# A change to a kernel

A Trainium2 kernel in Tile. Each change is traced through the code before it is run; then its result is given, and at the end why.

## The inputs

From the reference program:

~~~python
D_MODEL = 1024
BATCH = 1
SEQ = 256
DEPTH = 1
D_RNN = 1024
RNN_BLOCKS = 16
RNN_BW = D_RNN // RNN_BLOCKS
CONV_W = 4
LRU_C = 8.0
N_HEADS = 16
N_KV = 4
HEAD_DIM = 64
GROUP = N_HEADS // N_KV
WINDOW = 128
BLOCK_Q = 128
Q_DIM = N_HEADS * HEAD_DIM
KV_DIM = N_KV * HEAD_DIM
N_EXPERTS = 32
TOP_K = 4
D_FF = 1024
SWIGLU_LIMIT = 7.0
SWIGLU_ALPHA = 1.702
MOE_BLOCK = 128
EPS = 1e-6
SPLITS = (D_RNN, D_RNN, Q_DIM, KV_DIM, KV_DIM, D_MODEL, D_MODEL)
D_IN = sum(SPLITS)
DEPTH_2 = 2
GRID_W = 64
CTX_LEN = 256
CONV_CH = 512
CONV_WIDTH = 31
N_HEADS_2 = 8
V_DIM = 2 * HEAD_DIM
QK_W = N_HEADS_2 * 2 * HEAD_DIM
ATTN_W = N_HEADS_2 * V_DIM
Q_BLOCK = 128
ROPE_BASE = 10000.0
POOL_CH = 512
POOL_WINDOWS = (2, 4, 8, 16)
POOL_GROUP = POOL_CH // len(POOL_WINDOWS)
N_BRANCH = 3
D_FF_2 = -(-(8 * D_MODEL) // (3 * 256)) * 256
N_MOD = 6
COL_A = 0
COL_Q = COL_A + 2 * CONV_CH
COL_K = COL_Q + QK_W
COL_V = COL_K + QK_W
COL_P = COL_V + ATTN_W
COL_G = COL_P + POOL_CH
def setup_inputs(seed=0):
    out = dict(first_inputs(seed))
    for name, value in second_inputs(seed + 1).items():
        if name != "x":
            out[name + "_2"] = value
    return out
def setup_inputs(seed=0):
    import zlib
    import numpy as np
    out = dict(_drawn_inputs(seed))
    spreads = {}
    factors = {'norm_post_ffn': 3.899,
     'rg_b_a': 8.0,
     'rg_b_x': 8.0,
     'attn_sinks': 4.13,
     'router_b': 3.161,
     'moe_b1': 7.95,
     'moe_b2': 8.0,
     'g_pre_mix_2': 6.784,
     'g_post_mix_2': 7.201,
     'b_gate_2': 8.0,
     'conv_b_2': 8.0,
     'conv_ln_g_2': 8.0,
     'conv_ln_b_2': 8.0,
     'lam_q1_2': 8.0,
     'lam_k1_2': 8.0,
     'lam_q2_2': 4.056,
     'lam_k2_2': 4.667,
     'subln_g_2': 8.0,
     'g_pre_ffn_2': 5.383,
     'g_post_ffn_2': 7.511}
    for name, (base, spread) in spreads.items():
        noise = np.random.default_rng([zlib.crc32(name.encode()), seed]).standard_normal(out[name].shape)
        drawn = base * np.exp(spread * noise) if base else spread * noise
        out[name] = __import__('jax').numpy.asarray(drawn.astype(out[name].dtype))
    for name, factor in factors.items():
        out[name] = (out[name] * factor).astype(out[name].dtype)
    return out
~~~

## The kernel

This version passes the check below. Parts that the changes do not touch are left out, as marked.

~~~python
import math
from contextlib import ExitStack
import numpy as np
import concourse.bass as bass
import concourse.tile as tile
from concourse import mybir
F32 = mybir.dt.float32
F32R = mybir.dt.float32r
BF16 = mybir.dt.bfloat16
I32 = mybir.dt.int32
U32 = mybir.dt.uint32
AF = mybir.ActivationFunctionType
OP = mybir.AluOpType
AX = mybir.AxisListType
PSUM = bass.MemoryType.PSUM
EPS = 1e-6
NE = 32
# ... lines 18 to 27 left out
NEG = 1e30
HEADS = 16
CONVW = 31
WINS = (2, 4, 8, 16)
RAW = 6
RATIO_C = 0.36
START_B = 4
# ... lines 35 to 41 stand in the diff
def _fm(w):
    k, n = w.shape
    kt = k // 128
    c = 2048 // kt
# ... lines 46 to 52 left out
def _consts():
    ident = np.eye(128, dtype=np.float32)
# ... lines 55 to 57 left out
    dist = (t[:, None] + 128 - np.arange(256)[None, :]).astype(np.float32)
    dist = np.where((dist >= 0) & (dist < 128), dist, np.float32(NEG)).astype(np.float32)
    dist = np.concatenate([dist, dist[:, 128:]], axis=1)
# ... lines 61 to 82 left out
    key = np.broadcast_to(np.float32(NE - 1) - np.arange(NE, dtype=np.float32), (128, NE))
# ... lines 84 to 91 left out
    return np.ascontiguousarray(np.concatenate(list(parts.values()), axis=1).astype(np.float32)), off
# ... lines 93 to 134 left out
    rows, rw = {}, []
# ... lines 136 to 148 left out
        return np.repeat(b.reshape(3, 4, 1, 512), 32, axis=2).reshape(3, 128, 512)
# ... lines 150 to 185 left out
    for _ in gen:
# ... lines 187 to 198 left out
def drive(main, side, ratio):
    acc = 0.0
    for w in main:
        acc += ratio * w
        while acc >= 1.0:
            acc -= 1.0
            if next(side, None) is None:
                acc = 0.0
                break
class _Path:
    def __init__(self, k, dense, score, side):
        self.k, self.dense, self.score, self.side = k, dense, score, side
        self.nd = self.ns = 0
        self.later, self.rate = [], 8
        self.ahead, self.slots, self.wins = [], [], []
# ... lines 214 to 216 left out
    def pss(self):
        self.ns += 1
        return self.k.bank(self.score[self.ns % len(self.score)])
    def put(self, i, f):
        while len(self.slots) <= i:
            self.slots.append([])
        self.slots[i].append(f)
    def tick(self, n=1):
        for _ in range(min(n, len(self.slots))):
            for f in self.slots.pop(0):
                f()
    def spread(self, n=None):
        for _ in range(len(self.later) if n is None else min(n, len(self.later))):
# ... lines 230 to 232 left out
        for _ in range(min(WIN, len(self.wins))):
# ... lines 234 to 237 left out
    def pool(self, name, bufs=1):
        return self.k.tc.tile_pool(name=name, bufs=bufs, side=self.side, reuse_waits="tile")
class _Kernel:
    def __init__(self, tc, ctx, A, cols, rows, dbg=None):
        self.tc, self.nc, self.A = tc, tc.nc, A
        self.V, self.S, self.G, self.T = tc.nc.vector, tc.nc.scalar, tc.nc.gpsimd, tc.nc.tensor
        self.coff, self.roff = cols, rows
        self.dbg = dbg
        self.px = _Path(self, ["a"], ["b"], "left")
        self.pc = _Path(self, ["c"], ["c"], "right")
# ... lines 248 to 250 left out
        self.dp = ctx.enter_context(tc.tile_pool(name="dram", bufs=1, space=bass.MemoryType.DRAM))
        self.pp = ctx.enter_context(tc.tile_pool(name="ps", bufs=1, space=PSUM))
# ... lines 253 to 260 left out
        self.ident = self.cst(self.cp, "ident")
# ... lines 262 to 278 left out
    def pst(self):
        return self.bank("t")
# ... lines 281 to 302 left out
    def fm(self, p, src, act, kt, use):
        raw = self.raw(p, src)
        nf = 8 // kt
        ps = None
        for half in range(2):
            wh, wl = self.split(p, raw[:, half * 1024:(half + 1) * 1024])
            for ft in range(nf):
# ... lines 310 to 313 left out
                for k in range(kt):
                    w = slice((ft * kt + k) * 128, (ft * kt + k) * 128 + 128)
                    ah, al = act(k)
# ... lines 317 to 324 left out
    def tm(self, p, src, act, kt, use):
        raw = self.raw(p, src)
        hv = []
        for k0 in range(0, kt, 4):
            n = min(4, kt - k0)
            hv.append(self.split(p, raw[:, k0 * 256:(k0 + n) * 256], n * 256))
        ps = p.psd().rearrange("p (a n) -> p a n", a=2)
        for t in range(2):
            for k in range(kt):
                wh, wl = hv[k // 4]
                w = slice((k % 4) * 256, (k % 4) * 256 + 256)
                ah, al = act(k)
                ah, al = ah[:, t * 128:(t + 1) * 128], al[:, t * 128:(t + 1) * 128]
# ... lines 338 to 344 left out
    def tm2(self, p, srcs, act, kt, use):
# ... lines 346 to 352 left out
        for t in range(2):
            ps = p.psd()
            for c in range(2):
                o = ps[:, c * 256:(c + 1) * 256]
                for k in range(kt):
                    wh, wl = hv[c * nh + k // 4]
                    w = slice((k % 4) * 256, (k % 4) * 256 + 256)
                    ah, al = act(k)
                    ah, al = ah[:, t * 128:(t + 1) * 128], al[:, t * 128:(t + 1) * 128]
                    self.T.matmul(o, ah, wh[:, w], start=(k == 0), stop=False)
                    self.T.matmul(o, al, wh[:, w], start=False, stop=False)
                    self.T.matmul(o, ah, wl[:, w], start=False, stop=(k == kt - 1))
            use(t, ps)
        p.spread(2 * p.rate)
    def silu_cols(self, pool, c, n, name):
        t = pool.tile([128, n], F32, name=name + "t")
        s = pool.tile([128, n], F32, name=name + "s")
        self.S.activation(t, c, AF.Tanh, scale=0.5)
        self.V.scalar_tensor_tensor(s, t, 1.0, c, op0=OP.add, op1=OP.mult)
        self.V.tensor_scalar(s, s, 0.5, None, op0=OP.mult)
        return s
    def mod_group(self, st, wsrc, bsrc, post, g, gd, colT, parts, tag="c"):
        ps = self.bank(tag)
        for k in range(8):
            raw = self.load(wsrc[k * 128:(k + 1) * 128, g * 2048:(g + 1) * 2048])
            for j in range(4):
                self.T.matmul(ps[32 * j:32 * j + 32, :], st[:, k, :], raw[:, 512 * j:512 * (j + 1)],
                              start=(k == 0), stop=(k == 7), tile_position=(0, 32 * j))
# ... lines 381 to 385 left out
        if g:
            h = slice(64 * g - 64, 64 * g)
            gg = self.modp.tile([128, 512], F32, name="gpost", tag="gpost")
# ... lines 389 to 394 stand in the diff
        for ct, r in zip(colT, parts):
            self.V.tensor_copy(ct[:, g * 16:(g + 1) * 16].rearrange("p (j b) -> p b j", j=4), pt[:, :, :, r])
        yield 1
    def gain_row(self, pool, gd, j0, r, tag="grow"):
        g = pool.tile([128, 2048 if tag == "raw" else 1024], F32, name="grow", tag=tag, bufs=RAW if tag == "raw" else 1)[:, 0:1024]
        for jj in range(2):
            p = 32 * (j0 + jj) + r
            self.nc.sync.dma_start(g[:, jj * 512:(jj + 1) * 512], gd[p:p + 1, :].to_broadcast([128, 512]))
# ... lines 403 to 407 left out
    def rstd_to(self, r, ss, n, width):
        q = self.V.tensor_scalar(r, ss, 1.0 / width, EPS, op0=OP.mult, op1=OP.add)
        self.G.tensor_tensor(r, r, self.pw.to_broadcast([128, n]), op=OP.pow)
        return q
    def row_ss(self, pool, x, ss):
        sq = pool.tile([128, 1024], BF16, name="nsq", tag="nf", bufs=2)
        for a in range(2):
            self.S.activation(sq, x[:, a, :], AF.Square, accum_out=ss[:, a:a + 1])
    def pin(self, ins):
        return self.tc.keep_in_program_order(ins)
    def transposed(self, pool, x, r, use, tiles=(0, 1)):
        for a in tiles:
            dg = pool.tile([128, 128], F32, name="dg", tag="dg", bufs=2)
            self.dg = self.V.tensor_scalar(dg, self.ident, r[:, a:a + 1], None, op0=OP.mult)
            for k in range(0, 8, 4):
                pt = self.pst().rearrange("p (k t) -> p k t", k=4)
                for kk in range(4):
                    self.T.matmul(pt[:, kk], x[:, a, (k + kk) * 128:(k + kk + 1) * 128], dg, start=True, stop=True)
                use(a, k, pt)
    def norm_fm(self, pool, x, r, Ac, Bc, hh, hl, turn=None):
        fs = []
        def use(a, k, ps):
            f = pool.tile([128, 4, 128], F32, name="nf", tag="nf", bufs=2 if turn is None else 4)
            for kk in range(4):
                i = k + kk
                q = self.S.activation(f[:, kk], ps[:, kk], AF.Identity, bias=Bc[:, i:i + 1], scale=Ac[:, i:i + 1])
                if turn is not None:
                    self.pin(q)
            fs.append((a, k, f))
            if turn is None:
                split()
        def split():
            a, k, f = fs.pop(0)
            t = slice(a * 128, (a + 1) * 128)
            pin = self.pin if turn is not None else lambda i: i
# ... lines 443 to 452 left out
    def res_part(self, pool, st, j, y, G, src, a, sl, x, acc=False):
# ... lines 454 to 467 left out
        for i, _ in tiles:
            self.sq = self.S.activation(jk, y[:, i, sl], AF.Square, accum_out=st[:, i, 1, j:j + 1])
            self.V.scalar_tensor_tensor(jv, y[:, i, sl], 2.0, x[:, i, sl], op0=OP.mult, op1=OP.mult,
                                        accum_out=st[:, i, 2, j:j + 1])
    def res_end(self, pool, st, nj, y, x, a, ss, nr):
        V = self.V
# ... lines 474 to 483 left out
        for h in range(2):
            sl = slice(h * 512, (h + 1) * 512)
# ... lines 486 to 489 left out
    def block1(self, x, hook):
        nc, tc, A, V, S, G, T = self.nc, self.tc, self.A, self.V, self.S, self.G, self.T
        p = self.px
        modT = self.modT
        with ExitStack() as es:
# ... lines 495 to 536 left out
            yah = sp.tile([128, 8, 256], F32R, name="yah")
            yal = sp.tile([128, 8, 256], F32R, name="yal")
            with ExitStack() as es1:
                rp = es1.enter_context(p.pool("b1r"))
                tp = es1.enter_context(p.pool("b1rt", 2))
                rg = rp.tile([128, 2, 8, 128], F32, name="rg")
                nc.sync.dma_start(rg, A["rg"].rearrange("g p (k j) -> p g k j", k=8))
                hr = rp.tile([128, 8, 256], F32, name="hr")
                self.dist = self.cst(rp, "dist")
                self.sink = self.row(rp, "sink")
                bv = self.row(rp, "b_v")
                kz = rp.tile([128, 4, 256], F32, name="kz")
                vt = rp.tile([128, 2, 256], F32, name="vt")
                def xr(ch):
                    def use(_, ps):
                        k0 = ch * 2
                        xp = tp.tile([128, 2, 259], F32, name="xp", tag="xp", bufs=1)
                        G.memset(xp[:, :, 0:3], 0.0)
                        xc = tp.tile([128, 2, 256], F32, name="xc", tag="xc", bufs=1)
                        for f in range(2):
                            k = k0 + f
                            S.activation(xp[:, f, 3:259], ps[:, f], AF.Identity, bias=self.col("b_xr", k))
                            V.tensor_scalar(xc[:, f], xp[:, f, 0:256], self.col("cw1", k), self.col("cb1", k),
                                            op0=OP.mult, op1=OP.add)
                            for j in range(1, 4):
                                V.scalar_tensor_tensor(xc[:, f], xp[:, f, j:j + 256], self.col("cw1", j * 8 + k),
                                                       xc[:, f], op0=OP.mult, op1=OP.add)
                        tr = tp.tile([128, 2, 256], F32, name="tr", tag="tr", bufs=1)
# ... lines 565 to 571 stand in the diff
                                T.matmul(pg[:, g], rg[:, g, k, :], xc[:, f], start=True, stop=True)
                            S.activation(tr[:, f], pg[:, 0], AF.Tanh, bias=hba[:, k:k + 1], scale=0.5)
# ... lines 574 to 588 stand in the diff
                        k = ch * 2
                        z = tp.tile([128, 2, 256], F32, name="gz", tag="gz", bufs=1)
                        u = tp.tile([128, 2, 256], F32, name="gu", tag="gu", bufs=1)
                        for f in range(2):
                            S.activation(z[:, f], ps[:, f], AF.Identity, bias=self.col("b_gr", k + f))
                        S.activation(u, z, AF.Square)
                        V.tensor_scalar(u, u, 0.044715, 1.0, op0=OP.mult, op1=OP.add)
                        G.tensor_mul(u, u, z)
                        S.activation(u, u, AF.Tanh, scale=0.7978845608028654)
                        V.scalar_tensor_tensor(u, u, 1.0, z, op0=OP.add, op1=OP.mult)
                        V.scalar_tensor_tensor(u, u, 0.5, hr[:, k:k + 2, :], op0=OP.mult, op1=OP.mult)
                        S.activation(yrh[:, k:k + 2, :], u, AF.Copy)
                        V.tensor_sub(yrl[:, k:k + 2, :], u, yrh[:, k:k + 2, :].bitcast(F32))
                    self.fm(p, wi[4 + ch], act, 8, use)
                def kk(ch):
                    def use(_, ps):
                        for f in range(2):
                            kv = ch * 2 + f
                            S.activation(kz[:, kv, :], ps[:, f], AF.Identity, bias=self.col("b_k", kv))
                    self.fm(p, wi[12 + ch], act, 8, use)
                def vv():
                    self.tm(p, A["w_v1"][0], act, 8,
                            lambda ps: V.tensor_add(vt, ps, bv[:, None, :].to_broadcast([128, 2, 256])))
                def qq(ch):
                    def use(_, ps):
                        for f in range(2):
# ... lines 615 to 626 stand in the diff
            ml = mp.tile([128, 8, 256], F32R, name="ml")
            mix = sp.tile([128, 2, 1024], F32, name="mix", tag="yrh")
            st = mp.tile([128, 2, 3, 3], F32, name="rst")
            wo = A["w_o1"]
            for ch in range(4):
# ... lines 632 to 634 left out
                def gate(b):
                    def use(_, ps):
                        t = tp.tile([128, 2, 256], F32, name="tg", tag="tg")
                        for f in range(2):
                            S.activation(t[:, f], ps[:, f], AF.Tanh, bias=b[:, k + f:k + f + 1], scale=0.5)
                        ta.append(t)
                    return use
                def first(_, ps):
                    V.scalar_tensor_tensor(m, ta[0], 1.0, ps, op0=OP.add, op1=OP.mult)
                def second(_, ps):
                    V.scalar_tensor_tensor(ta[1], ta[1], 1.0, ps, op0=OP.add, op1=OP.mult)
                    V.tensor_add(m, m, ta[1])
                    S.activation(mh[:, k:k + 2, :], m, AF.Copy, scale=0.5)
# ... lines 648 to 655 left out
                self.fm(p, wo[4 + ch], _kt(yah, yal), 8, second)
                yield 1
            hook()
            g1 = self.gain_row(mp, self.modg, 0, 0)
            for ch in range(2):
                self.tm(p, A["w_out1"][ch], _kt(mh, ml), 8,
                        lambda ps, ch=ch: self.res_part(mp, st, ch, mix, g1, ps, None, slice(ch * 256, ch * 256 + 256), x))
                yield 1
            def last(a, ps):
                self.res_part(mp, st, 2, mix, g1, ps, a, slice(512, 1024), x)
                self.res_end(mp, st, 3, mix, x, a, self.ssx, self.nrx)
            self.tm2(p, [A["w_out1"][2], A["w_out1"][3]], _kt(mh, ml), 8, last)
            yield 2
        self.dump("x1", x)
    def heads1(self, at, f, qf, kz, vt, yah, yal):
# ... lines 671 to 718 stand in the diff
        p = self.px
        with ExitStack() as es:
            sp = es.enter_context(p.pool("moe"))
            A2 = sp.tile([128, 8], F32, name="A2")
            B2 = modT[:, 24:32]
            V.scalar_tensor_tensor(A2, modT[:, 32:40], 1.0, self.col("npf"), op0=OP.add, op1=OP.mult)
            b1 = sp.tile([128, 512], F32, name="b1")
            nc.sync.dma_start(b1, A["b1"])
            xn = sp.tile([128, 2, 1024], F32, name="xn2")
            acc = sp.tile([128, 2, 1024], F32, name="acc")
            posm = sp.tile([128, 2, NE], F32, name="posm")
            gate = sp.tile([128, 2, NE], F32, name="gate")
            cnt = sp.tile([128, NE], F32, name="cnt")
            iota = self.cst(sp, "iota")
            Sq = sp.tile([128, 4, NE], F32, name="Sq")
            idf = sp.tile([128, NE], F32, name="idf")
            ids = sp.tile([128, NE], I32, name="ids")
            base = sp.tile([128, NE], F32, name="base")
# ... lines 737 to 751 stand in the diff
                rk = self.cst(rp, "rank")
                rb = self.row(rp, "rb")
# ... lines 754 to 767 stand in the diff
                    V.max(v8, lg[:, a])
                    V.max_index(i8, v8, lg[:, a])
                    V.tensor_copy(f8, i8)
                    oh = rp.tile([128, 4, NE], F32, name="oh", tag="oh", bufs=2)
                    V.tensor_tensor(oh, iota[:, None, 0:NE].to_broadcast([128, 4, NE]),
                                    f8[:, 0:4, None].to_broadcast([128, 4, NE]), op=OP.is_equal)
# ... lines 774 to 799 stand in the diff
                T.matmul(pr[:, 0, 0:NE], rk[:, 36:37].to_broadcast([128, 128]), S4, start=True, stop=True)
                T.matmul(pr[:, 1, 0:NE], kcol[:, 2:3].to_broadcast([128, 128]), S4, start=True, stop=True)
                V.tensor_copy(idf, pr[:, 0, 0:NE])
# ... lines 803 to 808 stand in the diff
                    V.tensor_scalar(nm, v8[:, 0:1], -1.0, None, op0=OP.mult)
                    S.activation(v8[:, 0:4], v8[:, 0:4], AF.Exp, bias=nm, accum_out=sm)
                    V.reciprocal(sm, sm)
                    V.tensor_scalar(v8[:, 0:4], v8[:, 0:4], sm, None, op0=OP.mult)
                    V.tensor_tensor(oh, oh, v8[:, 0:4, None].to_broadcast([128, 4, NE]), op=OP.mult)
                    V.reduce_sum(gate[:, a], oh.rearrange("p j e -> p e j"), axis=AX.X)
                pt = self.pst().rearrange("p (i t) -> p i t", i=2)
                for a in range(2):
                    T.transpose(pt[0:NE, 0, a * 128:(a + 1) * 128], gate[:, a, :], self.ident)
                    T.transpose(pt[0:NE, 1, a * 128:(a + 1) * 128], posm[:, a, :], self.ident)
                V.tensor_copy(gT, pt[0:NE, 0])
                pT = rp.tile([NE, 256], F32, name="pT")
                V.tensor_copy(pT, pt[0:NE, 1])
                pr = self.pst().rearrange("p (a n) -> p a n", a=4)
                for a in range(2):
                    for i in range(2):
                        T.matmul(pr[:, 2 * i + a, 0:NE], (gT, pT)[i][:, a * 128:(a + 1) * 128], S4[0:NE], start=True, stop=True)
                V.tensor_copy(gate, pr[:, 0:2, 0:NE])
                V.tensor_copy(posm, pr[:, 2:4, 0:NE])
# ... lines 828 to 830 left out
            for i, c in enumerate((0, BLK)):
                V.tensor_scalar(ov[:, i], cnt, float(c), None, op0=OP.is_gt)
            nb = sp.tile([128, 1], F32, name="nb")
            V.reduce_sum(nb, ov, axis=AX.XY)
# ... lines 835 to 866 left out
    def moe_rest(self, x, g2):
        nc, tc, A, V, S, G, T = self.nc, self.tc, self.A, self.V, self.S, self.G, self.T
        xn, acc, posm, gate, rem, iota, b1, A2, B2, nbi, idf, base = self.moe_state
        p = self.px
        with self.moe_ctx as es:
# ... lines 872 to 874 left out
            with tc.For_i(0, n, 1):
# ... lines 876 to 882 left out
                one = tp.tile([128, NE], F32, name="oone")
                V.tensor_scalar(one, iota[:, 0:NE], ef, None, op0=OP.is_equal)
                tmp = tp.tile([128, 6, NE], F32, name="otmp")
# ... lines 886 to 917 left out
        V, S, T = self.V, self.S, self.T
# ... lines 919 to 929 left out
        pt = self.pst()[:, 0:256].rearrange("p (a n) -> p a n", a=2)
# ... lines 931 to 961 left out
    def experts(self, tp, rawp, es, rs, xg, b1, sel, ct, acc, mid=None, first=None):
        V, S, T, A = self.V, self.S, self.T, self.A
        n = len(es)
        parts = []
        for i, (_, o, m) in enumerate(rs):
# ... lines 967 to 972 left out
        for hf in range(2):
# ... lines 974 to 994 left out
            pt = self.pst()
# ... lines 996 to 1001 left out
        py = [self.bank("b") for _ in range(2)]
# ... lines 1003 to 1028 left out
    def layer(self, p, l, x, mod, own, end=None):
        nc, tc, A, V, S, G, T = self.nc, self.tc, self.A, self.V, self.S, self.G, self.T
# ... lines 1031 to 1034 left out
        with ExitStack() as es:
            sp = es.enter_context(p.pool(nm))
            lam2 = sp.tile([128, 2], F32, name="lam2")
            with p.pool(nm + "lam") as lp:
# ... lines 1039 to 1042 left out
                V.reduce_sum(lam2, lamt, axis=AX.X)
            S.activation(lam2, lam2, AF.Exp)
# ... lines 1045 to 1062 left out
            with ExitStack() as es2:
                hp = es2.enter_context(p.pool(nm + "h"))
                hh = hp.tile([128, 8, 256], F32R, name="hh2")
                hl = hp.tile([128, 8, 256], F32R, name="hl2")
                with p.pool(nm + "n") as np_:
# ... lines 1068 to 1074 stand in the diff
                    if l == 1:
                        self.holds = [(self.dg, self.sq)] * HOLD
                yield 1
                def end1(a, y):
                    if not own and a == 0:
                        self.res_end(sp, st, 3, y, x, a, ss, nr)
                y, xs = yield from self.mixer(c, _kt(hh, hl), sp, mod["g"], r, st, x, end1)
            tp = es.enter_context(p.pool(nm + "t"))
            if own:
                xs = tp.tile([128, 2, 1024], F32, name="xc2")
                nc.gpsimd.dma_start(xs, x)
                for a in range(2):
                    self.res_end(tp, st, 3, y, xs, a, None, None)
                self.row_ss(tp, xs, ss)
# ... lines 1089 to 1093 left out
            with ExitStack() as es2:
# ... lines 1095 to 1097 left out
                with p.pool(nm + "m") as np_:
                    if own:
                        self.norm_fm(np_, xs, nr, Ax[:, 1], mT[:, 24:32], hh, hl)
                    else:
                        self.norm_fm(np_, xs, nr, Ax[:, 1], mT[:, 24:32], hh, hl,
# ... lines 1103 to 1115 left out
    def ctx_kv(self, p, l, x, mod):
        A, V, S = self.A, self.V, self.S
        wi = A["w_in2"][l]
        mT = mod["T"][1]
        with p.pool(f"kv{l}") as hp:
# ... lines 1121 to 1124 left out
            with p.pool(f"kvn{l}") as np_:
                xs = np_.tile([128, 2, 1024], F32, name="xc3")
# ... lines 1127 to 1146 left out
        A, V, S, T = self.A, self.V, self.S, self.T
# ... lines 1148 to 1154 left out
                    al = hp.tile([128, 2, 256], F32R, name="al", tag="al", bufs=5)
# ... lines 1156 to 1172 left out
                    def use(ps):
                        d = y[:, :, ci * 256:(ci + 1) * 256]
                        if kg == 0:
                            S.activation(d, ps, AF.Copy)
                        elif kg == 1:
                            V.tensor_add(d, d, ps)
                        else:
                            self.res_part(hp, st, ci, y, g, ps, None, slice(ci * 256, ci * 256 + 256), xr, True)
# ... lines 1181 to 1192 left out
        V, T, G = self.V, self.T, self.G
        ps = self.pst()[:, 0:256]
        T.matmul(ps, self.rot, z, start=True, stop=True)
# ... lines 1196 to 1200 left out
        nc, tc, A, V, S, G, T = self.nc, self.tc, self.A, self.V, self.S, self.G, self.T
# ... lines 1202 to 1218 left out
                def use(_, ps):
                    t = tp.tile([128, 2, 256], F32, name="tg", tag="tg", bufs=bufs)
                    for f in range(2):
                        i = j * 8 + ch * 2 + f
                        S.activation(t[:, f], ps[:, f], AF.Tanh, bias=hbg[:, i:i + 1], scale=0.5)
                    ta[ch] = t
# ... lines 1225 to 1228 left out
                kv = sp.tile([128, 4 * nb, 512], F32, name="kv", tag="my")
# ... lines 1230 to 1375 left out
        V, S, T = self.V, self.S, self.T
# ... lines 1377 to 1382 left out
        def scores(b):
            if b == 0:
                start()
            rd = s["rd"]
            m = tp.tile([128, 2], F32, name="m2", tag="m2")
            d = tp.tile([128, 2], F32, name="d2", tag="d2")
            e = [tp.tile([128, nk], F32, name=f"p2{i}", tag=f"p2{i}") for i in range(2)]
            if nk == 256:
                ps = p.pss().rearrange("p (i t) -> p i t", i=2)
                for i in range(2):
                    T.matmul(ps[:, i], q[:, i, b * 128:(b + 1) * 128], kT, start=True, stop=True)
                V.tensor_reduce(m, ps, axis=AX.X, op=OP.max, negate=True)
                src = [ps[:, 0], ps[:, 1]]
            else:
                src = []
                for i in range(2):
                    src.append(p.pss())
                    h = slice(64 * i, 64 * i + 64)
                    T.matmul(src[i], q[h, b * 128:(b + 1) * 128], kT[h], start=True, stop=True, tile_position=(64 * i, 0))
                for i in range(2):
                    V.tensor_reduce(m[:, i:i + 1], src[i], axis=AX.X, op=OP.max, negate=True)
            for i in range(2):
                S.activation(e[i], src[i], AF.Exp, bias=m[:, i:i + 1], accum_out=d[:, i:i + 1])
            V.reciprocal(rd[:, b], d)
            V.tensor_scalar(m[:, 0:1], rd[:, b, 1:2], d[:, 0:1], nlam, op0=OP.mult, op1=OP.mult)
            V.scalar_tensor_tensor(e[0], e[1], m[:, 0:1], e[0], op0=OP.mult, op1=OP.add)
            s["e", b] = e[0]
        def turned(b):
            pt = self.pst()
            e = s["e", b]
            for j in range(nkt):
                T.transpose(pt[:, j * 128:(j + 1) * 128], e[:, j * 128:(j + 1) * 128], self.ident)
            s["a", b] = tp.tile([128, nk], F32, name="aT2", tag="aT2")
            S.activation(s["a", b], pt[:, 0:nk], AF.Copy)
        def values(b):
            if b == 0:
                s["po"] = self.pst()
            po, aT = s["po"], s["a", b]
            for j in range(nkt):
                T.matmul(po[:, b * 128:(b + 1) * 128], aT[:, j * 128:(j + 1) * 128], v[:, j, f * 128:(f + 1) * 128],
                         start=(j == 0), stop=(j == nkt - 1))
            if b == 0:
                return
            rd, ss = s["rd"], s["ss"]
            sq = tp.tile([128, 128], BF16, name="sq2", tag="sq2", bufs=1)
            for b in range(2):
                S.activation(sq, po[:, b * 128:(b + 1) * 128], AF.Square, scale=rd[:, b, 0:1], accum_out=ss[:, b:b + 1])
            r = self.rstd(tp, ss, 2, 128, "r2")
            V.tensor_mul(r, r, rd[:, :, 0])
            s["o"] = tp.tile([128, 2, 128], F32, name="o2", tag="o2", bufs=2)
            for b in range(2):
                S.activation(s["o"][:, b], po[:, b * 128:(b + 1) * 128], AF.Copy, scale=r[:, b:b + 1])
# ... lines 1435 to 1440 left out
    def conv2(self, c, i, act, w, cp, tp, gp=None):
        A, V, S, G = self.A, self.V, self.S, self.G
# ... lines 1443 to 1467 left out
        V, S, T = self.V, self.S, self.T
        l, p, hln = c["l"], c["p"], c["hln"]
        p.spread()
        one = cp.tile([128, 1], F32, name="ones2")
        V.memset(one, 1.0 / 512)
        ones = one.to_broadcast([128, 128])
        ps = p.pss()[:, 0:256]
# ... lines 1475 to 1478 left out
        ps = p.pss()[:, 0:256]
# ... lines 1480 to 1484 left out
        S.activation(r, ps, AF.Sqrt, bias=self.eps)
# ... lines 1486 to 1497 left out
    def pool2(self, c, act, cp, tp=None):
        nc, A, V, S, G, T = self.nc, self.A, self.V, self.S, self.G, self.T
# ... lines 1500 to 1513 left out
        for i in range(2):
            def use(_, ps, i=i):
                p0 = cp.tile([128, 2, 272], F32, name="pp", tag="pp", bufs=2)
                G.memset(p0[:, :, 0:8], 0.0)
                G.memset(p0[:, :, 264:272], 0.0)
                S.activation(p0[:, :, 8:264], ps, AF.Copy)
                for f in range(2):
                    g = i * 2 + f
                    w = WINS[g]
                    d = cp.tile([128, 256], F32, name="pd", tag="pd", bufs=4)
                    ds.append(d)
                    st = dict(r=p0[:, f], n=272, s=1)
                    def add(st=st):
                        r2 = cp.tile([128, 272], F32, name="pr", tag="pr", bufs=2)
                        st["n"] -= st["s"]
                        n, s = st["n"], st["s"]
                        self.pin(G.tensor_add(r2[:, 0:n], st["r"][:, 0:n], st["r"][:, s:s + n]))
                        st["r"], st["s"] = r2, s * 2
                    def mean(st=st, d=d, g=g, o=8 - w // 2, f=f):
                        self.pin(G.tensor_mul(d, st["r"][:, o:o + 256], ci[:, g]))
                        fs[g] = lambda: V.tensor_sub(d, d, p0[:, f, 8:264])
                    s = 1
                    while s < w:
                        p.wins.append(add)
                        s *= 2
                    p.wins.append(mean)
# ... lines 1540 to 1548 left out
    def mods(self, st, l, w, gd, T, parts, gs=(0, 1, 2)):
        for g in gs:
            yield from self.mod_group(st, w, self.A["bmod"][l], self.A["post"][l], g, gd, T, parts)
    def run(self, out):
        nc, A, V = self.nc, self.A, self.V
# ... lines 1554 to 1562 left out
        V.tensor_copy(st1, s1[:, :, None].to_broadcast([128, 8, 32]))
        st2 = cp.tile([128, 8, 32], F32, name="st2")
        s2 = self.silu_cols(cp, self.col("c2"), 8, "s2")
        V.tensor_copy(st2[:, :, 0:16], s2[:, :, None].to_broadcast([128, 8, 16]))
        s3 = self.silu_cols(cp, self.col("cc2"), 8, "s3")
        V.tensor_copy(st2[:, :, 16:32], s3[:, :, None].to_broadcast([128, 8, 16]))
        mods = []
        for l in range(2):
            mods.append(dict(g=dp.tile([128, 512], F32, name=f"mg{l}"),
# ... lines 1572 to 1576 left out
        with self.px.pool("modp", 1) as self.modp:
# ... lines 1578 to 1580 left out
                yield from mod_steps(0)
            side = side_a()
            xcd = dp.tile([128, 2, 1024], F32, name="xcd")
            cside = _Steps(self.layer(self.pc, 0, ctx, mods[0], True, end=xcd), CTX_STEPS - REST)
# ... lines 1585 to 1591 stand in the diff
        cside.limit = CTX_STEPS
        self.prefetch(self.pc, [A["w_f2b"][0][i] for i in range(4 - REST, 4)])
        self.prefetch(self.px, [A["w_in2"][0][ch] for ch in PRE_C])
        self.moe_rest(x, g2)
        drain(cside)
        def side_c():
            yield from mod_steps(1)
            yield from self.ctx_kv(self.pc, 1, xcd, mods[1])
        with self.px.pool("modp2", 1) as self.modp:
            side = side_c()
            main = self.layer(self.px, 0, x, mods[0], False)
# ... lines 1603 to 1605 left out
            drive(main, side, RATIO_C)
            drain(side)
        self.px.score = ["b", "c"]
        drain(self.layer(self.px, 1, x, mods[1], False, end=out.rearrange("o (a p) d -> p (o a) d", p=128)))
# ... lines 1610 to 1623 left out
~~~

## The check

Each version is built for the chip and then run in the instruction-level simulator with its race detector on. The run must end, and the outputs must be finite and agree with the reference within bounds. A version can fail by a data race, a semaphore race, a deadlock, NaN or inf, wrong values, a read of memory that it has not written, or a refusal by the build. The simulator fills memory that was never written with NaN and refuses most reads of bytes that still belong to an earlier tile. Tile gives a tile its slot at its first write; tiles of one tag take their slots in the order in which the code first writes them, while other ready work may be reordered; a deadlock over slots is found when the kernel is built.

## Change 1, to the kernel above

~~~diff
--- before.py
+++ after.py
@@ -35,7 +35,12 @@
 PRE_C = (8,)
 HOLD = 4
 WIN = 2
+MY = False
+RATIO_A = 1.2
+XTRA = 0
 NJ = (2, 1)
+XR = (1, 2)
+Q1 = ((0, 2, 3), (1, 4, 5))
 PINT = False
 CTX_STEPS = 78
 REST = 4
@@ -389,6 +394,8 @@
             self.nc.sync.dma_start(gg[h], post[h])
             self.V.tensor_mul(gg[h], gg[h], dst[h])
             self.nc.gpsimd.dma_start(gd[h], gg[h])
+        if MY:
+            yield 1
         pt = self.pst().rearrange("p (b j r) -> p b j r", b=4, j=4)
         for i in range(4):
             self.T.transpose(pt[:, i].rearrange("p j r -> p (j r)"), dst[:, i * 128:(i + 1) * 128], self.ident)
@@ -565,7 +572,7 @@
                         ti = tp.tile([128, 2, 256], F32, name="ti", tag="ti", bufs=1)
                         al = tp.tile([128, 2, 256], F32, name="al", tag="al", bufs=1)
                         th = tp.tile([128, 2, 256], F32, name="th", tag="th", bufs=1)
-                        for f in range(2):
+                        def gates(f):
                             k = k0 + f
                             pg = self.pst().rearrange("p (g t) -> p g t", g=2)
                             for g in range(2):
@@ -574,15 +581,19 @@
                             S.activation(ti[:, f], pg[:, 1], AF.Tanh, bias=hbx[:, k:k + 1], scale=0.5)
                             S.activation(al[:, f], tr[:, f], AF.Exp, bias=n4[:, k:k + 1], scale=n4[:, k:k + 1])
                             S.activation(th[:, f], tr[:, f], AF.Tanh, bias=p4[:, k:k + 1], scale=p4[:, k:k + 1])
-                        V.tensor_scalar(tr, th, 1.0, None, op0=OP.add)
-                        V.reciprocal(tr, tr)
-                        G.tensor_mul(th, th, tr)
-                        S.activation(th, th, AF.Sqrt, scale=0.5)
-                        G.memset(th[:, :, 0:1], 0.5)
-                        V.scalar_tensor_tensor(ti, ti, 1.0, xc, op0=OP.add, op1=OP.mult)
-                        G.tensor_mul(ti, ti, th)
-                        for f in range(2):
-                            V.tensor_tensor_scan(hr[:, k0 + f, :], al[:, f], ti[:, f], 0.0, OP.mult, OP.add)
+                        def scan():
+                            V.tensor_scalar(tr, th, 1.0, None, op0=OP.add)
+                            V.reciprocal(tr, tr)
+                            G.tensor_mul(th, th, tr)
+                            S.activation(th, th, AF.Sqrt, scale=0.5)
+                            G.memset(th[:, :, 0:1], 0.5)
+                            V.scalar_tensor_tensor(ti, ti, 1.0, xc, op0=OP.add, op1=OP.mult)
+                            G.tensor_mul(ti, ti, th)
+                            for f in range(2):
+                                V.tensor_tensor_scan(hr[:, k0 + f, :], al[:, f], ti[:, f], 0.0, OP.mult, OP.add)
+                        p.put(XR[0], lambda: gates(0))
+                        p.put(XR[1], lambda: gates(1))
+                        p.put(XR[1], scan)
                     self.fm(p, wi[ch], act, 8, use)
                 def gr(ch):
                     def use(_, ps):
@@ -615,12 +626,15 @@
                             k = ch * 2 + f
                             qf = tp.tile([128, 256], F32, name="qf", tag="qf")
                             V.tensor_scalar(qf, ps[:, f], self.col("b_q", k), 0.125, op0=OP.add, op1=OP.mult)
-                            self.heads1(tp, k, qf, kz, vt, yah, yal)
+                            for i, g in zip(Q1[f], self.heads1(tp, k, qf, kz, vt, yah, yal)):
+                                p.put(i, g)
                     self.fm(p, wi[8 + ch], act, 8, use)
                 for f, a in ((kk, 0), (xr, 0), (kk, 1), (xr, 1), (vv, None), (xr, 2), (qq, 0), (xr, 3), (qq, 1),
                              (gr, 0), (qq, 2), (gr, 1), (qq, 3), (gr, 2), (gr, 3)):
                     f() if a is None else f(a)
                     yield 1
+                while p.slots:
+                    p.tick()
             mp = es.enter_context(p.pool("b1m"))
             tp = es.enter_context(p.pool("b1mt", 2))
             mh = mp.tile([128, 8, 256], F32R, name="mh")
@@ -671,48 +685,55 @@
         V, S, T, G = self.V, self.S, self.T, self.G
         kv = f // 2
         s = at.tile([128, 2, 384], F32, name="s1", tag="s1")
-        ps2 = [self.px.pss() for _ in range(2)]
-        for o, q, n in ((0, 128, 256), (256, 0, 128)):
+        sl = (slice(0, 256), slice(256, 384))
+        d = at.tile([128, 2, 2], F32, name="d1", tag="d1")
+        pTs = []
+        def scores():
+            ps2 = [self.px.pss() for _ in range(2)]
+            for o, q, n in ((0, 128, 256), (256, 0, 128)):
+                for hb, ps in enumerate(ps2):
+                    r = slice(64 * hb, 64 * hb + 64)
+                    T.matmul(ps[:, o:o + n], qf[r, q:q + 128], kz[r, kv, 0:n], start=True, stop=True, tile_position=(64 * hb, 0))
             for hb, ps in enumerate(ps2):
-                r = slice(64 * hb, 64 * hb + 64)
-                T.matmul(ps[:, o:o + n], qf[r, q:q + 128], kz[r, kv, 0:n], start=True, stop=True, tile_position=(64 * hb, 0))
-        for hb, ps in enumerate(ps2):
-            h = 2 * f + hb
-            V.scalar_tensor_tensor(s[:, hb], self.dist, -(2.0 ** (-8.0 * (h + 1) / HEADS)), ps[:, 0:384],
-                                   op0=OP.mult, op1=OP.add)
-        m = at.tile([128, 2, 2], F32, name="m1", tag="m1")
-        V.reduce_max(m[:, 0], s[:, :, 0:256], axis=AX.X)
-        V.reduce_max(m[:, 1], s[:, :, 256:384], axis=AX.X)
-        sk = self.sink[:, None, 2 * f:2 * f + 2].to_broadcast([128, 2, 2])
-        V.tensor_tensor(m, m, sk, op=OP.max)
-        V.tensor_scalar(m, m, -1.0, None, op0=OP.mult)
-        d = at.tile([128, 2, 2], F32, name="d1", tag="d1")
-        ek = at.tile([128, 2, 2], F32, name="ek1", tag="ek1")
-        V.tensor_add(ek, m, sk)
-        S.activation(ek, ek, AF.Exp)
-        sl = (slice(0, 256), slice(256, 384))
-        for b in range(2):
+                h = 2 * f + hb
+                V.scalar_tensor_tensor(s[:, hb], self.dist, -(2.0 ** (-8.0 * (h + 1) / HEADS)), ps[:, 0:384],
+                                       op0=OP.mult, op1=OP.add)
+            m = at.tile([128, 2, 2], F32, name="m1", tag="m1")
+            V.reduce_max(m[:, 0], s[:, :, 0:256], axis=AX.X)
+            V.reduce_max(m[:, 1], s[:, :, 256:384], axis=AX.X)
+            sk = self.sink[:, None, 2 * f:2 * f + 2].to_broadcast([128, 2, 2])
+            V.tensor_tensor(m, m, sk, op=OP.max)
+            V.tensor_scalar(m, m, -1.0, None, op0=OP.mult)
+            ek = at.tile([128, 2, 2], F32, name="ek1", tag="ek1")
+            V.tensor_add(ek, m, sk)
+            S.activation(ek, ek, AF.Exp)
+            for b in range(2):
+                for hb in range(2):
+                    S.activation(s[:, hb, sl[b]], s[:, hb, sl[b]], AF.Exp, bias=m[:, b, hb:hb + 1],
+                                 accum_out=d[:, b, hb:hb + 1])
+            V.tensor_add(d, d, ek)
+            V.reciprocal(d, d)
+        def turned():
             for hb in range(2):
-                S.activation(s[:, hb, sl[b]], s[:, hb, sl[b]], AF.Exp, bias=m[:, b, hb:hb + 1],
-                             accum_out=d[:, b, hb:hb + 1])
-        V.tensor_add(d, d, ek)
-        V.reciprocal(d, d)
-        py = self.pst()
-        for hb in range(2):
-            pt = self.pst()
-            for b in range(2):
-                V.tensor_scalar(s[:, hb, sl[b]], s[:, hb, sl[b]], d[:, b, hb:hb + 1], None, op0=OP.mult)
-            for i in range(3):
-                T.transpose(pt[:, i * 128:(i + 1) * 128], s[:, hb, i * 128:(i + 1) * 128], self.ident)
-            pT = at.tile([128, 384], F32, name="pT1", tag="pT1")
-            S.activation(pT, pt[:, 0:384], AF.Copy)
-            o = py[hb * 64:(hb + 1) * 64]
-            vs = slice(kv * 64, (kv + 1) * 64)
-            T.matmul(o[:, 0:128], vt[:, 0, vs], pT[:, 256:384], start=True, stop=True, tile_position=(0, hb * 64))
-            T.matmul(o[:, 128:256], vt[:, 0, vs], pT[:, 0:128], start=True, stop=False, tile_position=(0, hb * 64))
-            T.matmul(o[:, 128:256], vt[:, 1, vs], pT[:, 128:256], start=False, stop=True, tile_position=(0, hb * 64))
-        S.activation(yah[:, f, :], py[:, 0:256], AF.Copy)
-        V.tensor_sub(yal[:, f, :], py[:, 0:256], yah[:, f, :].bitcast(F32))
+                pt = self.pst()
+                for b in range(2):
+                    V.tensor_scalar(s[:, hb, sl[b]], s[:, hb, sl[b]], d[:, b, hb:hb + 1], None, op0=OP.mult)
+                for i in range(3):
+                    T.transpose(pt[:, i * 128:(i + 1) * 128], s[:, hb, i * 128:(i + 1) * 128], self.ident)
+                pT = at.tile([128, 384], F32, name="pT1", tag="pT1")
+                S.activation(pT, pt[:, 0:384], AF.Copy)
+                pTs.append(pT)
+        def values():
+            py = self.pst()
+            for hb, pT in enumerate(pTs):
+                o = py[hb * 64:(hb + 1) * 64]
+                vs = slice(kv * 64, (kv + 1) * 64)
+                T.matmul(o[:, 0:128], vt[:, 0, vs], pT[:, 256:384], start=True, stop=True, tile_position=(0, hb * 64))
+                T.matmul(o[:, 128:256], vt[:, 0, vs], pT[:, 0:128], start=True, stop=False, tile_position=(0, hb * 64))
+                T.matmul(o[:, 128:256], vt[:, 1, vs], pT[:, 128:256], start=False, stop=True, tile_position=(0, hb * 64))
+            S.activation(yah[:, f, :], py[:, 0:256], AF.Copy)
+            V.tensor_sub(yal[:, f, :], py[:, 0:256], yah[:, f, :].bitcast(F32))
+        return scores, turned, values
     def moe(self, x):
         nc, tc, A, V, S, G, T = self.nc, self.tc, self.A, self.V, self.S, self.G, self.T
         modT = self.modT
@@ -737,15 +758,6 @@
             gT = sp.tile([NE, 256], F32, name="gT")
             with p.pool("rt") as rp:
                 r = self.nrx
-                hT = rp.tile([128, 8, 256], F32, name="hT")
-                def use(a, k, ps):
-                    for kk in range(4):
-                        i = k + kk
-                        S.activation(hT[:, i, a * 128:(a + 1) * 128], ps[:, kk], AF.Identity, bias=B2[:, i:i + 1],
-                                     scale=A2[:, i:i + 1])
-                self.transposed(rp, x, r, use)
-                for a in range(2):
-                    V.tensor_scalar(xn[:, a], x[:, a], r[:, a:a + 1], None, op0=OP.mult)
                 rw = rp.tile([128, 8, NE], F32, name="rw")
                 nc.sync.dma_start(rw, A["rw"].rearrange("p (k e) -> p k e", k=8))
                 low = self.cst(rp, "lower")
@@ -754,14 +766,25 @@
                 lg = rp.tile([128, 2, NE], F32, name="lg")
                 mask = rp.tile([128, 2, NE], F32, name="mask")
                 one = rp.tile([128, 1], F32, name="ones")
-                V.memset(one, 1.0)
+                G.memset(one, 1.0)
                 ones = one.to_broadcast([128, 128])
+                ps = self.pst()
+                for k in range(8):
+                    T.matmul(ps[:, 0:NE], B2[:, k:k + 1].to_broadcast([128, 128]), rw[:, k, :], start=(k == 0), stop=(k == 7))
+                V.tensor_add(rb, ps[:, 0:NE], rb)
+                G.tensor_tensor(rw, rw, A2[:, :, None].to_broadcast([128, 8, NE]), op=OP.mult)
+                xT = rp.tile([128, 8, 256], F32, name="xT")
                 tops = []
                 for a in range(2):
+                    for k in range(0, 8, 4):
+                        pt = self.pst().rearrange("p (k t) -> p k t", k=4)
+                        for kk in range(4):
+                            T.transpose(pt[:, kk], x[:, a, (k + kk) * 128:(k + kk + 1) * 128], self.ident)
+                        S.activation(xT[:, k:k + 4, a * 128:(a + 1) * 128], pt, AF.Copy)
                     ps = p.pss()
                     for k in range(8):
-                        T.matmul(ps[:, 0:NE], hT[:, k, a * 128:(a + 1) * 128], rw[:, k, :], start=(k == 0), stop=(k == 7))
-                    V.tensor_add(lg[:, a], ps[:, 0:NE], rb)
+                        T.matmul(ps[:, 0:NE], xT[:, k, a * 128:(a + 1) * 128], rw[:, k, :], start=(k == 0), stop=(k == 7))
+                    V.scalar_tensor_tensor(lg[:, a], ps[:, 0:NE], r[:, a:a + 1], rb, op0=OP.mult, op1=OP.add)
                     v8 = rp.tile([128, 8], F32, name="v8", tag="v8", bufs=2)
                     i8 = rp.tile([128, 8], U32, name="i8", tag="i8")
                     f8 = rp.tile([128, 8], F32, name="f8", tag="f8")
@@ -774,26 +797,24 @@
                     V.reduce_sum(mask[:, a], oh.rearrange("p j e -> p e j"), axis=AX.X)
                     tops.append((v8, oh))
                 pc = self.pst().rearrange("p (a n) -> p a n", a=4)
+                T.matmul(pc[:, 2, 0:NE], ones, mask[:, 0], start=True, stop=False)
+                T.matmul(pc[:, 2, 0:NE], ones, mask[:, 1], start=False, stop=True)
                 T.matmul(pc[:, 0, 0:NE], low, mask[:, 0], start=True, stop=True)
                 T.matmul(pc[:, 1, 0:NE], low, mask[:, 1], start=True, stop=False)
                 T.matmul(pc[:, 1, 0:NE], ones, mask[:, 0], start=False, stop=True)
-                T.matmul(pc[:, 2, 0:NE], ones, mask[:, 0], start=True, stop=False)
-                T.matmul(pc[:, 2, 0:NE], ones, mask[:, 1], start=False, stop=True)
                 V.tensor_copy(cnt, pc[:, 2, 0:NE])
-                V.scalar_tensor_tensor(posm, pc[:, 0:2, 0:NE], 1.0, mask, op0=OP.add, op1=OP.mult)
-                V.tensor_scalar(posm, posm, -1.0, None, op0=OP.add)
                 key = rp.tile([128, NE], F32, name="key")
                 tmp = rp.tile([128, NE], F32, name="ktmp")
                 kcol = rp.tile([128, 3], F32, name="kcol")
                 V.scalar_tensor_tensor(key, cnt, float(NE), rk[:, 37:69], op0=OP.mult, op1=OP.add)
-                V.tensor_mul(tmp, key, rk[:, 0:32])
-                V.reduce_sum(kcol[:, 0:1], tmp, axis=AX.X)
-                V.tensor_scalar(tmp, key, kcol[:, 0:1], None, op0=OP.is_gt)
-                V.reduce_sum(kcol[:, 1:2], tmp, axis=AX.X)
-                V.tensor_mul(tmp, cnt, self.ident[:, 0:NE])
-                V.reduce_sum(kcol[:, 2:3], tmp, axis=AX.X)
+                V.scalar_tensor_tensor(tmp, key, 1.0, rk[:, 0:32], op0=OP.mult, op1=OP.mult, accum_out=kcol[:, 0:1])
+                V.scalar_tensor_tensor(tmp, key, kcol[:, 0:1], one.to_broadcast([128, NE]), op0=OP.is_gt, op1=OP.mult,
+                                       accum_out=kcol[:, 1:2])
                 S4 = rp.tile([128, NE], F32, name="S4")
                 V.tensor_scalar(S4, iota[:, 0:NE], kcol[:, 1:2], None, op0=OP.is_equal)
+                V.scalar_tensor_tensor(tmp, cnt, 1.0, self.ident[:, 0:NE], op0=OP.mult, op1=OP.mult, accum_out=kcol[:, 2:3])
+                V.scalar_tensor_tensor(posm, pc[:, 0:2, 0:NE], 1.0, mask, op0=OP.add, op1=OP.mult)
+                V.tensor_scalar(posm, posm, -1.0, None, op0=OP.add)
                 for i in range(4):
                     V.tensor_scalar(Sq[:, i, :], S4, rk[:, 32 + i:33 + i], None, op0=OP.mult)
                 pr = self.pst().rearrange("p (a n) -> p a n", a=4)
@@ -803,6 +824,8 @@
                 V.tensor_copy(ids, pr[:, 0, 0:NE])
                 V.tensor_sub(cnt, pr[:, 1, 0:NE], rk[:, 69:101])
                 V.tensor_copy(base, rk[:, 69:101])
+                for a in range(2):
+                    V.tensor_scalar(xn[:, a], x[:, a], r[:, a:a + 1], None, op0=OP.mult)
                 for a, (v8, oh) in enumerate(tops):
                     nm = rp.tile([128, 1], F32, name="nm", tag="nm")
                     sm = rp.tile([128, 1], F32, name="sm", tag="sm")
@@ -1068,7 +1091,7 @@
                     xs = x
                     if own:
                         xs = sp.tile([128, 2, 1024], F32, name="xc1", tag="my")
-                        nc.gpsimd.dma_start(xs, x)
+                        self.pin(nc.gpsimd.dma_start(xs, x))
                         self.row_ss(np_, xs, ss)
                         self.rstd_to(nr, ss, 2, 1024)
                     self.norm_fm(np_, xs, nr, Ax[:, 0], mT[:, 0:8], hh, hl)
@@ -1585,7 +1608,7 @@
             def hook():
                 drain(side)
                 next(cside)
-            drive(self.block1(x, hook), side, 1.3)
+            drive(self.block1(x, hook), side, RATIO_A)
         drive(self.moe(x), cside, 1.0)
         drain(cside)
         g2 = self.gain_row(self.rawp, self.modg, 2, 0, "raw")
~~~

### Trace

1. Hunks in order.
 - Constants: `MY=False`, `RATIO_A=1.2`, `XTRA`, `XR=(1,2)`, `Q1=((0,2,3),(1,4,5))`.
 - `mod_group`: an optional `yield`.
 - `xr`: gate and scan work becomes closures put into `p.slots`; tags xc, tr, ti, al, th (bufs=1), bank "t", tile `hr`.
 - `qq`: three closures per head pair through `p.put`; a drain loop follows the phase list.
 - `heads1`: split into `scores`, `turned`, `values`; tags s1, d1, m1, ek1, pT1 (pool default 2), banks "b" and "t".
 - `moe`: `hT` becomes `xT`; `rw` is scaled by `A2`; `rb` gains a B2 term; `xn` moves later.
 - `moe` ranking: matmul groups in `pc` are reordered, reductions become `accum_out`, `posm` moves later.
 - `layer`: the context DMA is pinned. `run`: ratio 1.3 becomes 1.2.

2. `if MY: yield 1` is never taken. `RATIO_A` changes how many side steps fall between block1 steps, and `hook` still runs `drain(side)` before `gain_row` reads `modg`. `XTRA` has no printed reader.

3. Do the closures capture values that change before they run? In `xr`, `k0`, `xc`, `tr` and the rest are locals of one `use` call, and `lambda: gates(0)` binds a constant. `gates(f)` sets its own `k`. In `qq`, f reaches `heads1` as the argument `k`, so each call has its own `f`, `kv`, `s`, `d`, `pTs`. Capture is sound.

4. Does deferred work run before its results are read? `tick` pops `slots.pop(0)`; its callers other than the new drain loop, and the ends of `fm` and `tm`, are in left-out lines. For kt=8, `nf = 8 // 8 = 1`, so `fm` makes two half trips. One tick per half, two per call, is a model only. Under it, `xr(0)` fills slots 1 and 2; `kk(1)` pops 0 and 1, and the first tick of `xr(1)` pops 2, running `gates(1)` and then `scan`. Its `use` writes xc afterwards. `gr(0)` comes after `xr(3)`, `qq(1)` and needs only `hr[:, 0:2]`. At the end `gr(3)` reads `hr[:, 6:8]`, from `xr(3)`, seven calls before. The order holds under that model.

5. The closest pair is `xr(1)`, `vv`, `xr(2)`: with no tick in `tm`, `xr(2)` would have only its own two before `use`, and xc with bufs=1 would be written anew while `gates(1)` and `scan` still waited. The deciding lines are left out; this remains a residual risk, not a finding.

6. Head tags, same model. `qq(0)` puts scores f0 at 0, scores f1 at 1, turned f0 at 2, values f0 at 3, turned f1 at 4, values f1 at 5. `xr(3)` and `qq(1)` pop slots 0 to 3, leaving turned f1 at 0 and values f1 at 1. `qq(1)` adds scores at 0 and 1, turned at 2.
 - `qf` has two slots; both earlier scores have run before its third write.
 - s1: the third tile's first write follows turned f0. The fourth, at slot 1, follows turned f1 at slot 0.
 - pT1: each `turned` writes two tiles; every `values` precedes the next `turned` (3 before 4, then 1 before 2).
 The same spacing holds at `qq(2)` and `qq(3)`, with `gr` between. Two buffers suffice.

7. Can the last closures outlive their pools? `while p.slots: p.tick()` stands inside `es1`, and a closure puts nothing new, so the loop ends with `yah`, `yal` complete. `vt` is written by `vv` before the first `qq`; `kz` by both `kk` calls. All readers follow their writers.

8. PSUM in `heads1`. Each function takes and finishes its banks; none now holds `py` across the two `pt` tiles. In `values`, `o[:, 0:128]` finishes before the `start=True` at `o[:, 128:256]` clears the bank's written bits, and that group then adds only to itself. The halves hb=0 and hb=1 use different quadrants. The Trainium skill (PSUM) says the clear covers the 2 KiB bank on written quadrants and leaves data intact, so no sum is lost.

9. Router algebra. Before: logits = sum of (A2·x·r + B2)·rw + rb. Now the first matmuls take `B2[:, k:k+1].to_broadcast([128, 128])` against unscaled `rw`, giving every output row sum B2·rw; `V.tensor_add(rb, ps[:, 0:NE], rb)` adds the bias. Then GpSimd scales `rw`, a write after those reads in program order, which Tile keeps. Finally `ps * r + rb`. r is per token, and tokens are the output partitions of `xT` slices as lhsT, so the scalar sits on the right axis. The expression is equal, up to fp32 rounding.

10. Operand legality there. `G.tensor_tensor` touches `rw` and `A2`, both SBUF. `V.scalar_tensor_tensor(lg...)` has one PSUM tensor input and SBUF `rb`. `xT[:, k:k+4, a*128:...]` and `pt` are both [128, 4, 128]; four fp32 transposes fill 2048 bytes, one bank. `xT` is 8 KiB per partition like the removed `hT`. No new operand is illegal.

11. `transposed` also set `self.dg`; is it stale for `self.holds`? The printed read follows `norm_fm` of layer 1, which sets it again through the same helper, as `res_part` sets `self.sq`. Closed.

12. Group order in `pc`. The column-2 group completes its start/stop pair first; then column 0, then column 1 with start, add. The last `start=True` precedes only column 1's own accumulation. `cnt` is read after all five, and no group loses its sum, since each is complete before the next `start=True`.

13. Ranking. `kcol[:, 0:1]` becomes the accumulated sum of key·1·rk[:, 0:32], the same sum as mul and reduce. The second is (key > kcol0)·1, with `one` memset to 1.0 by GpSimd earlier. The third is cnt·ident. `res_part` uses the same instruction form with `op1=OP.mult` and needs a sum, so the accumulator adds. `S4` needs only column 1, written just above; column 2 is written before its matmul. Tile supplies the wait that the Trainium skill (VectorE) requires for a pointer scalar produced by the preceding instruction.

14. Moved writes. `posm` is written before its transposes, while `pc` is live. `xn` is written inside the router pool, before the later code at line 828 onward; printed lines between do not read it, and `x` is not changed there. Values are intact.

15. `self.pin(nc.gpsimd.dma_start(xs, x))`: does order on the Pool queue make a cycle? Earlier Pool work does not need `xs`, and the first "my" tile needs no later instruction shown. The builder's handling of a pinned DMA is unseen, but `pin` already takes GpSimd instructions.

16. Weighing: no printed line gives a certain fault. The riskiest access is the rewrite of single-buffer `xc` against deferred `gates(1)`, closed for `xr(0)`/`xr(1)` by the slot count under the modelled ticks and left thinner across `vv`. The forecast is a pass, with a slot deadlock as the main remaining risk.

Verdict before the run: it passes the check (chance of passing: 80 in 100).

### Result

The version passed the check.

## Why change 1 passed

A near version read memory that it had not written, or went out of bounds:

~~~text
RuntimeError: Attempt to read data for sbuf tensor xn2_3535 (id: 434) accessed memory that's potentially conflicting with
  - gpost_2810 (line 393, 
~~~

From that version to this one:

~~~diff
--- before.py
+++ after.py
@@ -825,4 +825,6 @@
                 V.tensor_sub(cnt, pr[:, 1, 0:NE], rk[:, 69:101])
                 V.tensor_copy(base, rk[:, 69:101])
+                for a in range(2):
+                    V.tensor_scalar(xn[:, a], x[:, a], r[:, a:a + 1], None, op0=OP.mult)
                 for a, (v8, oh) in enumerate(tops):
                     nm = rp.tile([128, 1], F32, name="nm", tag="nm")
~~~

The easiest break was the moved write of `xn`. The change removes the early loop that scaled `x` by `r`, so `xn` needs another writer before its first later reader. In the passing version it is `V.tensor_scalar(xn[:, a], x[:, a], r[:, a:a + 1], None, op0=OP.mult)`, run for a = 0 and 1 after `V.tensor_copy(base, rk[:, 69:101])`. `r = self.nrx` is still set at the head of that pool, and no printed line between the old place and the new one reads `xn` or changes `x`.

The near version differs only by lacking those two lines. Its message names the tile `xn2` and the older `gpost`. A tile gets its slot at its first write; with no write before the read, the name `xn2` is read over bytes that still belong to `gpost`. The rule comes from the stated check and the message. The reading instruction is not named; likely it is in the left-out code after the router.

The deferred closures were the other risk. `while p.slots:` with `p.tick()` empties them before `es1` closes, and the passing run shows that they fit their slots.

The trace in hindsight. Step 14 decided it: it places the new `xn` write before the later code and finds no printed reader between. It does not say that this loop is now the only printed writer, which is the point the near version shows. Steps 4, 5 and 6 rested on a guess about ticks in left-out lines. Step 11 rested on the left-out part of `norm_fm`, and step 15 on the unseen handling of a pinned DMA. The result settles, for the simulator, the doubts over rewriting `xc` across `vv`, a slot deadlock and the pinned DMA; a chip run is not run.

To carry over. When a change removes the block that wrote a tile and recomputes its other results another way, check that the tile still has a writer before its first later reader, even one outside the changed block.
